# A change to a kernel

A Trainium2 kernel in raw Bass. Each change is traced through the code before it is run; then its result is given, and at the end why.

## The inputs

From the reference program:

~~~python
D_MODEL = 2048
BATCH = 1
SEQ = 256
DEPTH = 1
DEC_BATCH = 8
DEC_SEQ = 1
PAST_LEN = 2048
PAGE_SIZE = 128
D_RNN = D_MODEL
RNN_BLOCKS = 16
RNN_BW = D_RNN // RNN_BLOCKS
LRU_C = 8.0
CONV_W = 4
SSM_EXPAND = 2
D_SSM = SSM_EXPAND * D_MODEL
SSM_HEAD_DIM = 64
SSM_HEADS = D_SSM // SSM_HEAD_DIM
SSM_GROUPS = 8
SSM_STATE = 128
SSM_CHUNK = 128
D_XBC = D_SSM + 2 * SSM_GROUPS * SSM_STATE
MOE_GROUPS = 4
MOE_EXPERTS_PER_GROUP = 4
N_EXPERTS = MOE_GROUPS * MOE_EXPERTS_PER_GROUP
MOE_TOPK = 2
D_EXPERT = 512
EPS = 1e-6
IN_SIZES = (D_RNN, D_RNN, D_SSM, D_XBC, SSM_HEADS, D_MODEL, D_MODEL)
D_IN = sum(IN_SIZES)
IN_SPLITS = [int(v) for v in np.cumsum(IN_SIZES)[:-1]]
kernel_name = "griffin_ssd_hier_moe_step"
~~~

The reference program's inputs, by name, type and shape:

~~~text
x_prompt: float32 [1, 256, 2048]
x_sample: float32 [8, 1, 2048]
state_rglru_conv: float32 [1, 8, 3, 2048]
state_rglru_h: float32 [1, 8, 2048]
state_ssd_conv: float32 [1, 8, 3, 6144]
state_ssd_h: float32 [1, 8, 64, 64, 128]
norm_mix: float32 [1, 2048]
w_in: float32 [1, 2048, 18496]
conv_rnn_w: float32 [1, 4, 2048]
conv_rnn_b: float32 [1, 2048]
lru_wa: float32 [1, 16, 128, 128]
lru_ba: float32 [1, 16, 128]
lru_wx: float32 [1, 16, 128, 128]
lru_bx: float32 [1, 16, 128]
lru_lambda: float32 [1, 2048]
conv_ssd_w: float32 [1, 4, 6144]
conv_ssd_b: float32 [1, 6144]
dt_bias: float32 [1, 64]
a_log: float32 [1, 64]
d_skip: float32 [1, 64]
norm_ssd: float32 [1, 4096]
w_up_rnn: float32 [1, 2048, 2048]
w_up_ssd: float32 [1, 4096, 2048]
w_out: float32 [1, 2048, 2048]
norm_ffn: float32 [1, 2048]
w_route_group: float32 [1, 2048, 4]
b_route_group: float32 [1, 4]
w_route_expert: float32 [1, 2048, 16]
b_route_expert: float32 [1, 16]
w_exp_gate: float32 [1, 16, 2048, 512]
w_exp_up: float32 [1, 16, 2048, 512]
w_exp_down: float32 [1, 16, 512, 2048]
norm_final: float32 [2048]
~~~

## The kernel

This version passes the check below. Parts that the changes do not touch are left out, as marked.

~~~python
from contextlib import ExitStack
import concourse.bass as bass
from concourse import mybir
from concourse.alu_op_type import AluOpType as ALU
F32 = mybir.dt.float32
F32R = mybir.dt.float32r
ACT = mybir.ActivationFunctionType
AX = mybir.AxisListType
P = 128
D = 2048
ND = D // P
SEQ = 256
NB = 8
T = SEQ + NB
CH = 128
HEADS, HD, NS, GROUPS = 64, 64, 128, 8
HG = HEADS // GROUPS
D_SSM = HEADS * HD
D_XBC = D_SSM + 2 * GROUPS * NS
NX = D_XBC // P
# ... lines 21 to 23 left out
SLOTS = 64
# ... lines 25 to 31 left out
RX, RY, Z, XBC = 0, D, 2 * D, 2 * D + D_SSM
DT = XBC + D_XBC
GR = DT + HEADS
GS = GR + D
V_MIX, V_CRW, V_CRB, V_BA, V_BX = 0, 16, 80, 96, 112
V_LAM, V_NSSD, V_FFN, V_FIN, V_CSB, V_CSW = 128, 144, 176, 192, 208, 256
NV = V_CSW + TAPS * NX
FIRST = ND
RNN_N, BC_N, SSD_N, GATE_N, OUT_N = 4, 4, GROUPS, 4, 4
BC_SLAB, BC_ROUND = 12, 24
SSD_SLAB, SSD_ROUND = 16, 28
GATE_SLAB, GATE_ROUND = 40, 76
OUT_SLAB, OUT_ROUND = 48, 84
# ... lines 45 to 51 left out
class Events:
    def __init__(self, events, before=None, repeats=1):
# ... lines 54 to 61 left out
    def full(self, name, it=0):
        return it * len(self.events) + (self.start + self.index[name] + 1)
# ... lines 64 to 66 left out
SETUP = Events([("vec", 0), ("hr", 1), ("hs0", 2), ("hs1", 3), ("hs2", 0), ("ss1", 1), ("dt", 2),
# ... lines 68 to 79 left out
ROUND_EVENTS = MOE_END.end - ROUTE.end
# ... lines 81 to 86 stand in the diff
FINAL = Events([("ss3", 0)] + OUTT_EVENTS)
def wait_pos(eng, sem, value):
    if not (isinstance(value, int) and value <= 0):
        eng.wait_ge(sem, value)
def build_program(nc, a, o):
    w_in = a["w_in"][0].rearrange("(k p) n -> p k n", p=P)
    w_upr = a["w_up_rnn"][0].rearrange("(s k p) n -> s p k n", p=P, k=4)
    w_ups = a["w_up_ssd"][0].rearrange("(s k p) n -> s p k n", p=P, k=4)
    w_out = a["w_out"][0].rearrange("(k p) n -> p k n", p=P)
# ... lines 96 to 99 left out
    h1_dram = o["s_hs"][0].rearrange("b (t h) p n -> t (h p) b n", h=2)
# ... lines 101 to 112 stand in the diff
        hist_r = sb("hist_r", ND, 32)
        stash_r = sb("stash_r", ND, 27)
# ... lines 115 to 117 left out
        ident = sb("ident", P)
# ... lines 119 to 124 left out
        wts = sb("wts", 5, HEADS)
        dt_f = sb("dt_f", T)
# ... lines 127 to 137 stand in the diff
        cx = mixer.take("cx", 4, T)
        yv = cv[:, :, 0:T]
        with Scope() as s:
# ... lines 141 to 144 left out
            dtw = s.take("dtw", ND, HEADS)
            sm_u, sm_e, sm_r, sm_s, sm_p = [s.take(f"sm{k}", T) for k in range(5)]
            dt_b, a_neg, d_bc = s.take("dt_b", 1), s.take("a_neg", 1), s.take("d_bc", HEADS)
            dt_tok, tot, dg = s.take("dt_tok", 2, HEADS), s.take("tot", 2, HEADS), s.take("dg", 2, HEADS)
            lm = s.take("lm", 5, ND)
# ... lines 150 to 159 stand in the diff
            dm = [dm2[:, c, :, :] for c in range(2)]
# ... lines 161 to 172 left out
            hf = xd[3].rearrange("p (t n) -> p t n", n=NS)
# ... lines 174 to 192 stand in the diff
            wr = s.take("wr", ND, 20)
# ... lines 194 to 210 left out
        acc = [ctx.enter_context(nc.psum_tensor(f"acc{j}", [P, 512], F32)) for j in range(4)]
        side = [ctx.enter_context(nc.psum_tensor(f"side{j}", [P, 512], F32)) for j in range(4)]
        landed = [sem(f"chunk_landed{q}") for q in range(4)]
        tile_done = sem("tile_done")
        acc_free = [sem(f"acc_free{j}") for j in range(4)]
        side_full = sem("side_full")
        side_free = [sem(f"side_free{j}") for j in range(4)]
        barrier = sem("barrier")
        x_landed, small_landed = sem("x_landed"), sem("small_landed")
# ... lines 220 to 224 left out
        sq_ready, root_ready, xn_ready = sem("sq_ready"), sem("root_ready"), sem("xn_ready")
        xt_done = sem("xt_done")
# ... lines 227 to 231 left out
        m2_ready, mult_ready, gelu_ready, y_ready = (sem("m2_ready"), sem("mult_ready"), sem("gelu_ready"),
                                                     sem("y_ready"))
# ... lines 234 to 243 left out
        sg_ready, merged_ready, xtile_ready = sem("sg_ready"), sem("merged_ready"), sem("xtile_ready")
        wr_landed, member_ready, rounds_ready = sem("wr_landed"), sem("member_ready"), sem("rounds_ready")
# ... lines 246 to 251 stand in the diff
        hidh_ready, hidt_ready = sem("hidh_ready"), sem("hidt_ready")
# ... lines 253 to 258 left out
        def meet(eng, n):
            eng.drain().then_inc(barrier, 1)
# ... lines 261 to 275 stand in the diff
            xp_rows = a["x_prompt"][0].rearrange("(b p) n -> p b n", p=P)
            sp.dma_start(xtok0[:, 0:2, :], xp_rows).then_inc(x_landed, 16)
            sp.dma_start(xtok0[0:NB, 2, :], a["x_sample"][:, 0, :]).then_inc(x_landed, 16)
# ... lines 279 to 285 stand in the diff
                    sp.wait_ge(side_full, RNN.full("i3", i - 1))
# ... lines 287 to 304 stand in the diff
                    sp.dma_start(h1_dram[bass.ds(g * 4 + q, 1), :, :, :].squeeze(0), h_ring[:, q, :, :])\
                        .then_inc(h_stored[q], 16)
                sp.wait_ge(hf_ready, g + 1)
                sp.dma_start(hp_dram[:, bass.ds(g * 4, 4), :], hf[:, :, :]).then_inc(hf_stored, 16)
# ... lines 309 to 325 left out
            with sp.Fori(1, GROUPS) as g:
                ssd_load(g, g * 3 + (SSD_SLAB - 1), False)
# ... lines 328 to 338 stand in the diff
                             (row_r[0:24, :], o["s_cr"][0].rearrange("b k n -> (b k) n")),
                             (row_r[24:27, :], o["p_cr"][0, 0]),
                             (row_h[0:1, :], o["p_hr"][0]), (row_h[1:9, :], o["s_hr"][0])):
                sp.dma_start(dst, src).then_inc(stored, 16)
            sp.wait_ge(stored, 96)
# ... lines 344 to 352 stand in the diff
            sp.dma_start(br[:, 0:4], a["b_route_group"].broadcast_to([P, 4])).then_inc(wr_landed, 16)
            sp.dma_start(br[:, 4:20], a["b_route_expert"].broadcast_to([P, 16])).then_inc(wr_landed, 16)
            def moe_chunk(n, q, src):
                sp.wait_ge(lo_ready, n * 2 - 6)
                sp.dma_start(ring[:, q, :, :], src).then_inc(landed[q], 16)
# ... lines 358 to 363 left out
            def pair_load(n, i, skip):
                for k in range(skip, PAIR_CHUNKS):
                    q, e = k % 4, i * 2 + (1 if GATE1 <= k < DOWN0 or k >= DOWN1 else 0)
                    if k >= DOWN0:
                        src = d_src(e, q)
                    else:
                        src = e_src(w_gate if k // 4 in (GATE0 // 4, GATE1 // 4) else w_up, e, q)
# ... lines 371 to 391 left out
        def _(pe):
# ... lines 393 to 396 left out
            def k_chunk(slab, rnd, q, rhs):
                pe.wait_ge(landed[q], slab * 16 + 16)
                for j in range(4):
                    if q == 0:
                        wait_pos(pe, acc_free[j], rnd)
                    for k in range(4):
                        mm = pe.matmul(acc[j][:, 0:T], ring[:, q, k, j * P:(j + 1) * P], rhs[:, 4 * q + k, :],
                                       start=(q == 0 and k == 0), stop=(q == 3 and k == 3))
                    mm.then_inc(tile_done, 1)
            def k_slab(slab, rnd, rhs):
                for q in range(4):
                    k_chunk(slab, rnd, q, rhs)
            def row_chunk(slab, rnd, q, rhs):
                pe.wait_ge(landed[q], slab * 16 + 16)
                for j in range(4):
                    wait_pos(pe, acc_free[j], rnd + q)
                    for k in range(4):
# ... lines 414 to 419 stand in the diff
                for k in range(n):
# ... lines 421 to 426 stand in the diff
                n = min(P, NV - k * P)
                mm = pe.transpose(b[:, k * P:k * P + n], vrow[0:n, k, :], ident[0:n, 0:n])
# ... lines 429 to 433 left out
            for m in range(3):
                b = event(SETUP, f"hs{m}")
                for t in range(16):
# ... lines 437 to 456 stand in the diff
# ... lines 457 to 467 left out
            def gates(i, k, name):
                for j in range(4):
                    b = event(RNN, f"{name}{j}", i)
# ... lines 471 to 494 stand in the diff
# ... lines 495 to 499 left out
                def cs_rows(k):
                    b = event(SSD, f"cs{k}", g)
                    for m in range(2):
                        mm = pe.matmul(b[:, m * SEQ:(m + 1) * SEQ], sel[0:HEADS, 2 * k + m, :],
                                       cs_f[0:HEADS, :], start=True, stop=True)
# ... lines 505 to 510 stand in the diff
# ... lines 511 to 514 left out
                pe.transpose(b[0:NB, 3 * CH:4 * CH], ccur[:, SEQ:T], ident[:, :]).then_inc(side_full, 1)
# ... lines 516 to 586 left out
            for k in range(20):
                b = event(ROWS, f"row{k}")
                for m in range(4):
                    if k < 12:
                        mm = pe.transpose(b[0:27, m * P:(m + 1) * P], stash_s[:, 4 * k + m, :], ident[:, :])
                    elif k < 16:
                        mm = pe.transpose(b[0:27, m * P:(m + 1) * P], stash_r[:, 4 * (k - 12) + m, :], ident[:, :])
# ... lines 594 to 612 stand in the diff
# ... lines 613 to 765 left out
# ... lines 766 to 771 stand in the diff
                for j in range(4):
                    acc_wait(slab, j)
                    act.activation(xp[:, j, HIST:S0], acc[j][:, 0:SEQ], ACT.Copy)
                    act.activation(xp[:, j, S0:XPW].rearrange("p (b k) -> p b k", k=TAPS)[:, :, HIST],
                                   acc[j][:, SEQ:T], ACT.Copy).then_inc(acc_free[j], 1)
                act.drain().then_inc(xp_in, 1)
# ... lines 778 to 781 left out
            def root(table, name, n, it=0):
                act.wait_ge(side_full, table.full(name, it))
                act.activation(rs[:, :], side[table.bank[name]][:, 0:T], ACT.Sqrt, bias=eps[:, 0:1],
                               scale=1.0 / n).then_inc(side_free[table.bank[name]], 1)
# ... lines 786 to 813 left out
            for t in range(ND):
                act.wait_ge(tile_done, t + 1)
                act.activation(xT0[:, t, :], acc[t % 4][:, 0:T], ACT.Copy).then_inc(xt_done, 1)
# ... lines 817 to 822 stand in the diff
            act.activation(a_neg[0:HEADS, :], a_neg[0:HEADS, :], ACT.Exp).then_inc(act_step, 1)
            act.wait_ge(dve_step, 2)
            act.activation(sm_e[0:HEADS, :], sm_u[0:HEADS, :], ACT.Exp, scale=-1.0).then_inc(act_step, 1)
            act.wait_ge(dve_step, 3)
            act.activation(sd_f[0:HEADS, 0:NB], sm_r[0:HEADS, SEQ:T], ACT.Exp).then_inc(act_step, 1)
# ... lines 828 to 835 stand in the diff
                    act.activation(ge[:, j, :], acc[j][:, 0:T], ACT.Gelu_apprx_tanh).then_inc(acc_free[j], 1)
                act.drain().then_inc(gelu_ready, 1)
                for name, dst, col in (("r", gr, V_BA), ("i", gi, V_BX)):
                    for j in range(4):
# ... lines 840 to 860 stand in the diff
                    act.wait_ge(side_full, SSD.full("y1", g - 1))
# ... lines 862 to 890 left out
            with act.Fori(1, GROUPS) as g:
# ... lines 892 to 897 stand in the diff
                for j in range(4):
                    acc_wait(slab, j)
# ... lines 900 to 909 stand in the diff
# ... lines 910 to 978 left out
        def _(dve):
            def acc_wait(slab, q, j):
                dve.wait_ge(tile_done, slab * 16 + (FIRST + 4 * q + j + 1))
            def free(table, name):
                return side_free[table.bank[name]]
# ... lines 984 to 990 stand in the diff
                    return vec[:, bass.ds(w_col + (k * w_step + j), 1)]
                for j in range(4):
                    dve.tensor_scalar(cv[:, j, :], xp[:, j, 0:CVW], tap(0, j), vec[:, bass.ds(b_col + j, 1)],
                                      ALU.mult, ALU.add)
                for k in (1, 2):
                    dve.drain()
                    for j in range(4):
# ... lines 998 to 1003 stand in the diff
                    dve.scalar_tensor_tensor(
                        cx[:, j, SEQ:T],
                        xp[:, j, S0:XPW].rearrange("p (b k) -> p b k", k=TAPS)[:, :, HIST], tap(3, j),
                        cvs(j), ALU.mult, ALU.add)
                dve.drain().then_inc(conv_done, 1)
            def cvs(j):
                return cv[:, j, S0:CVW:TAPS]
            def add_round(slab, q, dst):
                for j in range(4):
# ... lines 1013 to 1018 stand in the diff
                dve.drain()
                for t in range(n):
                    dve.scalar_tensor_tensor(dst[:, t, :], src[:, t, :], gain(t), rs[:, :], ALU.mult, ALU.mult)
# ... lines 1022 to 1048 left out
            dve.drain()
# ... lines 1050 to 1057 stand in the diff
                     sm_p[:, 0:ND], 1)
            dve.tensor_scalar(c8[:, 0, :], lm[:, 2, :], -8.0, None, ALU.mult)
            dve.tensor_scalar(c8[:, 1, :], lm[:, 2, :], 8.0, None, ALU.mult)
            dve.wait_ge(side_full, SETUP.full("dt"))
# ... lines 1062 to 1092 left out
            dve.wait_ge(act_step, 5)
# ... lines 1094 to 1113 stand in the diff
                dve.tensor_tensor(gi[:, :, :], gi[:, :, :], gm[:, :, :], ALU.mult)
                dve.tensor_tensor(gs[:, :, :], ga[:, :, SEQ:T], hist_r[:, bass.ds(i * 4, 4), 24:32], ALU.mult)
                dve.drain()
                wait_pos(dve, h_stashed, i)
                for j in range(4):
                    dve.tensor_tensor_scan(hh[:, j, 0:SEQ], ga[:, j, 0:SEQ], gi[:, j, 0:SEQ], 0.0,
# ... lines 1120 to 1140 stand in the diff
                                  mask[:, :].unsqueeze(1).broadcast_to([P, 2, CH]), ALU.mult)\
# ... lines 1142 to 1226 left out
            for q in range(4):
# ... lines 1228 to 1233 stand in the diff
            dve.drain().then_inc(merged_ready, 1)
            for n in range(4):
# ... lines 1236 to 1254 stand in the diff
            def tt(out, x, y, op):
# ... lines 1256 to 1433 left out
        def _(pool):
# ... lines 1435 to 1443 left out
# ... lines 1444 to 1452 stand in the diff
                pool.tensor_copy(xp[:, :, S0:XPW].rearrange("p t (b k) -> p t b k", k=TAPS)[:, :, :, 0:HIST],
                                 src.rearrange("p t (b k) -> p t b k", k=HIST)).then_inc(hist_in, 1)
# ... lines 1455 to 1462 left out
            def rnn(i):
                t4 = bass.ds(i * 4, 4)
                hist(i, hist_r[:, t4, 0:24])
                stash(i, stash_r[:, t4, :])
                pool.wait_ge(y_ready, i + 1)
                pool.tensor_copy(stash_h[:, t4, :], hh[:, :, SEQ - 1:T]).then_inc(h_stashed, 1)
# ... lines 1469 to 1471 left out
            with pool.Fori(0, BC_N) as i:
                t4 = bass.ds(i * 4 + 32, 4)
# ... lines 1474 to 1479 stand in the diff
                if not first:
                    pool.wait_ge(side_full, SSD.full("sd", g - 1))
# ... lines 1482 to 1554 left out
~~~

## The check

Each version is built for the chip and then run in the instruction-level simulator with its race detector on. The run must end, and the outputs must be finite and agree with the reference within bounds. A version can fail by a data race, a semaphore race, a deadlock, NaN or inf, wrong values, a read of memory that it has not written, or a refusal by the build. The simulator fills memory that was never written with NaN and refuses most reads of bytes that still belong to an earlier tile.

## Change 1, to the kernel above

~~~diff
--- before.py
+++ after.py
@@ -81,6 +81,9 @@
 ROUND_BANK = [x - y for x, y in zip(MOE_END.bank_end, ROUTE.bank_end)]
 GATE0, UP0, GATE1, UP1, DOWN0, DOWN1 = range(0, 24, 4)
 PAIR_CHUNKS = 24
+DENSE_TURNS = 4
+DENSE_AHEAD = DENSE_TURNS // 2
+NO_SPLIT = 4 * (GATE_SLAB - SSD_SLAB)
 TURNS = 6
 AHEAD = TURNS // 2
 ROUND_CHUNKS = PAIRS * PAIR_CHUNKS
@@ -101,12 +104,17 @@
     hp_dram = o["p_hs"][0, 0].rearrange("(t h) p n -> (h p) t n", h=2)
     lru_w = [a[n][0].rearrange("t c d -> c t d") for n in ("lru_wa", "lru_wx")]
     with ExitStack() as ctx:
-        def sb(name, *free):
-            return ctx.enter_context(nc.sbuf_tensor(name, [P, *free], F32))
+        class Scope(ExitStack):
+            def take(self, name, *free, dt=F32):
+                return self.enter_context(nc.sbuf_tensor(name, [P, *free], dt))
+        def sb(name, *free, dt=F32):
+            return ctx.enter_context(nc.sbuf_tensor(name, [P, *free], dt))
         def sem(name):
             return ctx.enter_context(nc.semaphore(name))
         ring = sb("ring", 4, 4, 512)
-        big = sb("big", 3 * ND * T)
+        with Scope() as s:
+            big = s.take("big", 3 * ND * T)
+        rnn_r, ssd_r, bc_r = [sb(n, ND, T, dt=F32R) for n in ("rnn_r", "ssd_r", "bc_r")]
         part = [big[:, k * ND * T:(k + 1) * ND * T] for k in range(3)]
         acc_rnn, acc_ssd, bc = [p.rearrange("p (t n) -> p t n", n=T) for p in part]
         vec = sb("vec", NV)
@@ -127,11 +135,13 @@
         cs_f = sb("cs_f", SEQ)
         sd_f = sb("sd_f", 2 * NB)
         rs = sb("rs", T)
-        class Scope(ExitStack):
-            def take(self, name, *free, dt=F32):
-                return self.enter_context(nc.sbuf_tensor(name, [P, *free], dt))
+        def weight_parts(scope, name, turns):
+            return list(zip(*[(scope.take(f"{name}_h{k}", 2, 512, dt=F32R),
+                               scope.take(f"{name}_l{k}", 2, 512, dt=F32R)) for k in range(turns)]))
+        with Scope() as s:
+            xn = s.take("xn", ND, T)
         norm = Scope()
-        xn = norm.take("xn", ND, T)
+        xn_r = norm.take("xn_r", ND, T, dt=F32R)
         mixer = Scope()
         xp = mixer.take("xp", 4, XPW)
         cv = mixer.take("cv", 4, CVW)
@@ -150,10 +160,12 @@
         xtok0 = big[:, ND * T:ND * T + 3 * D].rearrange("p (b n) -> p b n", n=D)
         xT0 = acc_rnn
         with Scope() as s:
-            gr, gi, ga, gt, gm, hh, ge, yr = [s.take(n, 4, T) for n in
-                                              ("gr", "gi", "ga", "gt", "gm", "hh", "ge", "yr")]
+            gr, gi, ga, gt, gm, hh, ge = [s.take(n, 4, T) for n in ("gr", "gi", "ga", "gt", "gm", "hh", "ge")]
+            yr_h, yr_l = s.take("yr_h", 4, T, dt=F32R), s.take("yr_l", 4, T, dt=F32R)
             lruw = s.take("lruw", 2, 4, P)
             gs = s.take("gs", 4, NB)
+            parts_rnn = weight_parts(s, "rnn", DENSE_TURNS)
+        xn_h, xn_l = xn_r, ssd_r
         with Scope() as s:
             sz, yn = s.take("sz", 4, T), s.take("yn", 4, T)
             dm2 = s.take("dm2", 2, HG, CH)
@@ -174,19 +186,22 @@
             sd = s.take("sd", 4, 2 * NB)
             xdt_s, ys = s.take("xdt_s", 4, NB), s.take("ys", 4, NB)
             cur_cs, cur_w, cur_d = s.take("cur_cs", 2, HG), s.take("cur_w", 5, HG), s.take("cur_d", 4)
+        mixer.close()
+        tail = Scope()
+        parts_out = weight_parts(tail, "out", DENSE_TURNS)
         with Scope() as s:
             row_s, row_r, row_h = s.take("row_s", D_XBC), s.take("row_r", D), s.take("row_h", D)
             g1, g2 = s.take("g1", 4, T), s.take("g2", 4, T)
-        mixer.close()
+        gate_h, gate_l = bc_r, xn_r
         with Scope() as s:
             xtok = s.take("xtok", 3, D)
             xtile = s.take("xtile", 3, 512)
+        tail.close()
         xres = bc
         sq2 = acc_rnn
         norm.close()
         with Scope() as s:
-            w_l, w_h = zip(*[(s.take(f"w_l{k}", 2, 512, dt=F32R), s.take(f"w_h{k}", 2, 512, dt=F32R))
-                             for k in range(TURNS)])
+            w_h, w_l = weight_parts(s, "moe", TURNS)
             xg_h, xg_l = s.take("xg_h", ND, P, dt=F32R), s.take("xg_l", ND, P, dt=F32R)
             hid_h, hid_l = s.take("hid_h", 4, P, dt=F32R), s.take("hid_l", 4, P, dt=F32R)
             y_h, y_l = s.take("y_h", D, dt=F32R), s.take("y_l", D, dt=F32R)
@@ -246,6 +261,9 @@
         moe_consts, xt_ready, route_exp = sem("moe_consts"), sem("xt_ready"), sem("route_exp")
         pick_ready, spread_ready = sem("pick_ready"), sem("spread_ready")
         hi_ready, lo_ready = sem("hi_ready"), sem("lo_ready")
+        dense_high, dense_low = sem("dense_high"), sem("dense_low")
+        first_half_used = sem("first_half_used")
+        xn_high, xn_split, xn_whole = sem("xn_high"), sem("xn_split"), sem("xn_whole")
         moe_used = sem("moe_used")
         xgh_ready, xg_ready = sem("xgh_ready"), sem("xg_ready")
         hgate_ready, hid_ready = sem("hgate_ready"), sem("hid_ready")
@@ -261,15 +279,19 @@
             eng.wait_ge(barrier, ENG * n)
         @block.sync
         def _(sp):
-            def chunk(slab, q, src):
-                if not (isinstance(slab, int) and slab == 0):
+            def chunk(slab, q, src, split=None):
+                if isinstance(slab, int) and slab == 0:
+                    pass
+                elif split is None:
                     sp.wait_ge(tile_done, (slab - 1) * 16 + (FIRST + 4 * q + 4))
+                else:
+                    sp.wait_ge(dense_low, slab * 8 + (2 * q - 6 - 2 * split))
                 sp.dma_start(ring[:, q, :, :], src).then_inc(landed[q], 16)
-            def k_chunk(slab, q, w, col):
-                chunk(slab, q, w[:, 4 * q:4 * q + 4, bass.ds(col, 512)])
-            def row_chunk(slab, q, w, i):
+            def k_chunk(slab, q, w, col, split=None):
+                chunk(slab, q, w[:, 4 * q:4 * q + 4, bass.ds(col, 512)], split)
+            def row_chunk(slab, q, w, i, split=None):
                 chunk(slab, q, w[bass.ds(i, 1), :, :, 512 * q:512 * q + 512].squeeze(0)
-                      if not isinstance(i, int) else w[i, :, :, 512 * q:512 * q + 512])
+                      if not isinstance(i, int) else w[i, :, :, 512 * q:512 * q + 512], split)
             def e_chunk(slab, q, w, e):
                 chunk(slab, q, w[bass.ds(e, 1), :, 4 * q:4 * q + 4, :].squeeze(0)
                       if not isinstance(e, int) else w[e, :, 4 * q:4 * q + 4, :])
@@ -279,7 +301,7 @@
             sp.dma_start(dtw[:, :, :], w_in[:, :, DT:DT + HEADS]).then_inc(dtw_landed, 16)
             def rnn_load(i, slab, up):
                 for q in range(4):
-                    k_chunk(slab, q, w_in, i * 512 + RX)
+                    k_chunk(slab, q, w_in, i * 512 + RX, 0)
                 if isinstance(i, int) and i == 0:
                     sp.wait_ge(barrier, ENG * 1)
                 else:
@@ -287,18 +309,18 @@
                 for k in range(2):
                     sp.dma_start(lruw[:, k, :, :], lru_w[k][:, bass.ds(i * 4, 4), :]).then_inc(lru_landed, 16)
                 for q in range(4):
-                    k_chunk(slab + 1, q, w_in, i * 512 + RY)
+                    k_chunk(slab + 1, q, w_in, i * 512 + RY, 0)
                 if up:
                     for q in range(4):
-                        row_chunk(slab + 2, q, w_upr, i - 1)
+                        row_chunk(slab + 2, q, w_upr, i - 1, 0)
             rnn_load(0, 0, False)
             with sp.Fori(1, RNN_N) as i:
                 rnn_load(i, i * 3 - 1, True)
             for q in range(4):
-                row_chunk(BC_SLAB - 1, q, w_upr, RNN_N - 1)
+                row_chunk(BC_SLAB - 1, q, w_upr, RNN_N - 1, 0)
             with sp.Fori(0, BC_N) as i:
                 for q in range(4):
-                    k_chunk(i + BC_SLAB, q, w_in, i * 512 + (XBC + D_SSM))
+                    k_chunk(i + BC_SLAB, q, w_in, i * 512 + (XBC + D_SSM), 0)
             def store_states(g):
                 for q in range(4):
                     sp.wait_ge(h_new, g * 4 + (q + 1))
@@ -328,11 +350,17 @@
             for q in range(4):
                 row_chunk(GATE_SLAB - 1, q, w_ups, GROUPS - 1)
             store_states(GROUPS - 1)
-            with sp.Fori(0, GATE_N) as j:
+            for q in range(4):
+                k_chunk(GATE_SLAB, q, w_in, GR)
+            with sp.Fori(0, GATE_N - 1) as j:
                 for q in range(4):
-                    k_chunk(j * 2 + GATE_SLAB, q, w_in, j * 512 + GR)
+                    k_chunk(j * 2 + (GATE_SLAB + 1), q, w_in, j * 512 + GS, NO_SPLIT)
                 for q in range(4):
-                    k_chunk(j * 2 + (GATE_SLAB + 1), q, w_in, j * 512 + GS)
+                    k_chunk(j * 2 + (GATE_SLAB + 2), q, w_in, j * 512 + (GR + 512), NO_SPLIT)
+            for q in range(4):
+                k_chunk(OUT_SLAB - 1, q, w_in, GS + 512 * (GATE_N - 1), NO_SPLIT)
+            for q in range(4):
+                k_chunk(OUT_SLAB, q, w_out, 0, NO_SPLIT)
             sp.wait_ge(rows_ready, 1)
             for src, dst in ((row_s[0:24, :], o["s_cs"][0].rearrange("b k n -> (b k) n")),
                              (row_s[24:27, :], o["p_cs"][0, 0]),
@@ -344,9 +372,9 @@
             sp.wait_ge(barrier, ENG * 4)
             sp.dma_start(xtok[:, 0:2, :], xp_rows).then_inc(x_landed, 16)
             sp.dma_start(xtok[0:NB, 2, :], a["x_sample"][:, 0, :]).then_inc(x_landed, 16)
-            with sp.Fori(0, OUT_N) as j:
+            with sp.Fori(1, OUT_N) as j:
                 for q in range(4):
-                    k_chunk(j + OUT_SLAB, q, w_out, j * 512)
+                    k_chunk(j + OUT_SLAB, q, w_out, j * 512, NO_SPLIT)
             sp.wait_ge(barrier, ENG * 5)
             sp.dma_start(wr[:, :, 0:4], a["w_route_group"][0].rearrange("(k p) n -> p k n", p=P)).then_inc(wr_landed, 16)
             sp.dma_start(wr[:, :, 4:20], a["w_route_expert"][0].rearrange("(k p) n -> p k n", p=P)).then_inc(wr_landed, 16)
@@ -414,6 +442,36 @@
                         mm = pe.matmul(acc[j][:, 0:T], ring[:, q, k, j * P:(j + 1) * P], rhs[:, k, :],
                                        start=(k == 0), stop=(k == 3))
                     mm.then_inc(tile_done, 1)
+            def split_chunk(slab, rnd, q, parts, x_h, x_l, row=False, skipped=0):
+                w_h, w_l = parts
+                t0 = 0 if row else 4 * q
+                def product(j, half):
+                    turn = (2 * q + half) % DENSE_TURNS
+                    for k in range(2):
+                        t, c = t0 + 2 * half + k, slice(j * P, (j + 1) * P)
+                        start = half == 0 and k == 0 and (q == 0 or row)
+                        stop = half == 1 and k == 1 and (row or q == 3)
+                        pe.matmul(acc[j][:, 0:T], w_h[turn][:, k, c], x_h[:, t, :], start=start, stop=False)
+                        pe.matmul(acc[j][:, 0:T], w_l[turn][:, k, c], x_h[:, t, :], start=False, stop=False)
+                        mm = pe.matmul(acc[j][:, 0:T], w_h[turn][:, k, c], x_l[:, t, :], start=False, stop=stop)
+                    if half == 1:
+                        mm.then_inc(tile_done, 1)
+                    elif j == 3:
+                        mm.then_inc(first_half_used, 1)
+                low_count = slab * 8 + (2 * q + 1 - 2 * skipped)
+                if row:
+                    pe.wait_ge(dense_low, low_count + 1)
+                    for j in range(4):
+                        wait_pos(pe, acc_free[j], rnd + q)
+                        product(j, 0)
+                        product(j, 1)
+                else:
+                    for half in range(2):
+                        pe.wait_ge(dense_low, low_count + half)
+                        for j in range(4):
+                            if half == 0 and q == 0:
+                                wait_pos(pe, acc_free[j], rnd)
+                            product(j, half)
             def norm_sum(table, name, squares, n, count):
                 pe.wait_ge(sq_ready, count)
                 b = event(table, name)
@@ -421,6 +479,14 @@
                     mm = pe.matmul(b[:, 0:T], ones[:, :], squares[:, k, :], start=(k == 0), stop=(k == n - 1))
                 mm.then_inc(side_full, 1)
             pe.wait_ge(consts, 4)
+            pe.wait_ge(x_landed, 32)
+            for t in range(ND):
+                j = t % 4
+                wait_pos(pe, xt_done, t - 3)
+                for b2, n in ((0, P), (1, P), (2, NB)):
+                    mm = pe.transpose(acc[j][:, b2 * P:b2 * P + n], xtok0[0:n, b2, t * P:(t + 1) * P],
+                                      ident[0:n, 0:n])
+                mm.then_inc(tile_done, 1)
             pe.wait_ge(small_landed, 16 * 18)
             b = event(SETUP, "vec")
             for k in range(4):
@@ -437,20 +503,12 @@
                     c = (16 * m + t) * P
                     mm = pe.transpose(b[:, 24 * t:24 * t + 24], hrow_s[0:24, c:c + P], ident[0:24, 0:24])
                 mm.then_inc(side_full, 1)
-            pe.wait_ge(x_landed, 32)
-            for t in range(ND):
-                j = t % 4
-                wait_pos(pe, xt_done, t - 3)
-                for b2, n in ((0, P), (1, P), (2, NB)):
-                    mm = pe.transpose(acc[j][:, b2 * P:b2 * P + n], xtok0[0:n, b2, t * P:(t + 1) * P],
-                                      ident[0:n, 0:n])
-                mm.then_inc(tile_done, 1)
             norm_sum(SETUP, "ss1", sq, ND, 1)
             pe.wait_ge(xn_ready, 1)
             pe.wait_ge(dtw_landed, 16)
             b = event(SETUP, "dt")
             for k in range(ND):
-                mm = pe.matmul(b[0:HEADS, 0:T], dtw[:, k, :], xn[:, k, :], start=(k == 0), stop=(k == ND - 1))
+                mm = pe.matmul(b[0:HEADS, 0:T], dtw[:, k, :], xT0[:, k, :], start=(k == 0), stop=(k == ND - 1))
             mm.then_inc(side_full, 1)
             pe.wait_ge(tok_ready, 1)
             b = event(SETUP, "dtt")
@@ -471,24 +529,29 @@
                     pe.matmul(b[:, 0:T], lruw[:, k, j, :], cx[:, j, :], start=True, stop=True)\
                         .then_inc(side_full, 1)
             def rnn(i, slab, rnd, up):
-                k_slab(slab, rnd, xn)
-                k_slab(slab + 1, rnd + 1, xn)
+                for k in range(2):
+                    for q in range(4):
+                        split_chunk(slab + k, rnd + k, q, parts_rnn, xn_h, xn_l)
                 pe.wait_ge(conv_done, i + 1)
                 pe.wait_ge(lru_landed, i * 32 + 32)
                 gates(i, 0, "r")
+                if up:
+                    pe.wait_ge(y_ready, i)
+                    split_chunk(slab + 2, rnd + 2, 0, parts_rnn, yr_h, yr_l, row=True)
                 gates(i, 1, "i")
                 if up:
-                    pe.wait_ge(y_ready, i)
-                    for q in range(4):
-                        row_chunk(slab + 2, rnd + 2, q, yr)
+                    for q in range(1, 4):
+                        split_chunk(slab + 2, rnd + 2, q, parts_rnn, yr_h, yr_l, row=True)
+            pe.wait_ge(xn_split, 1)
             rnn(0, 0, 0, False)
             with pe.Fori(1, RNN_N) as i:
                 rnn(i, i * 3 - 1, i * 6 - 4, True)
             pe.wait_ge(y_ready, RNN_N)
             for q in range(4):
-                row_chunk(BC_SLAB - 1, BC_ROUND - 4, q, yr)
+                split_chunk(BC_SLAB - 1, BC_ROUND - 4, q, parts_rnn, yr_h, yr_l, row=True)
             with pe.Fori(0, BC_N) as i:
-                k_slab(i + BC_SLAB, i + BC_ROUND, xn)
+                for q in range(4):
+                    split_chunk(i + BC_SLAB, i + BC_ROUND, q, parts_rnn, xn_h, xn_l)
             meet(pe, 2)
             def ssd(g, slab, rnd, up):
                 pe.wait_ge(cur_ready, g * 4 + 3)
@@ -505,6 +568,7 @@
                     mm.then_inc(side_full, 1)
                 cs_rows(0)
                 cs_rows(1)
+                pe.wait_ge(xn_whole, 1)
                 k_chunk(slab, rnd, 0, xn)
                 cs_rows(2)
                 cs_rows(3)
@@ -594,19 +658,22 @@
                     else:
                         mm = pe.transpose(b[0:9, m * P:(m + 1) * P], stash_h[:, 4 * (k - 16) + m, :], ident[:, :])
                 mm.then_inc(side_full, 1)
+            pe.wait_ge(xn_split, 2)
             with pe.Fori(0, GATE_N) as j:
-                k_slab(j * 2 + GATE_SLAB, j * 2 + GATE_ROUND, xn)
-                k_slab(j * 2 + (GATE_SLAB + 1), j * 2 + (GATE_ROUND + 1), xn)
+                for k in range(2):
+                    for q in range(4):
+                        split_chunk(j * 2 + (GATE_SLAB + k), j * 2 + (GATE_ROUND + k), q, parts_out,
+                                    gate_h, gate_l, skipped=NO_SPLIT)
             meet(pe, 4)
             with pe.Fori(0, OUT_N) as j:
                 for q in range(3):
-                    k_chunk(j + OUT_SLAB, j + OUT_ROUND, q, acc_rnn)
+                    split_chunk(j + OUT_SLAB, j + OUT_ROUND, q, parts_out, rnn_r, ssd_r, skipped=NO_SPLIT)
                 pe.wait_ge(xtile_ready, j + 1)
                 for m in range(4):
                     for b2, n in ((0, P), (1, P), (2, NB)):
                         pe.matmul(acc[m][:, b2 * P:b2 * P + n], xtile[0:n, b2, m * P:(m + 1) * P],
                                   ident[0:n, 0:n], start=False, stop=False)
-                k_chunk(j + OUT_SLAB, j + OUT_ROUND, 3, acc_rnn)
+                split_chunk(j + OUT_SLAB, j + OUT_ROUND, 3, parts_out, rnn_r, ssd_r, skipped=NO_SPLIT)
             meet(pe, 5)
             norm_sum(ROUTE, "ss2", sq2, ND, 2)
             pe.wait_ge(xn_ready, 2)
@@ -766,6 +833,16 @@
         def _(act):
             def acc_wait(slab, j):
                 act.wait_ge(tile_done, slab * 16 + (FIRST + 12 + j + 1))
+            def dense_highs(parts, slab, ks, skipped=0):
+                for k in ks:
+                    act.wait_ge(landed[k % 4], slab * 16 + (16 * (k // 4) + 16))
+                    for half in range(2):
+                        if half == 0:
+                            wait_pos(act, first_half_used, slab * 4 + (k - DENSE_AHEAD + 1 - skipped))
+                        else:
+                            act.wait_ge(tile_done, slab * 16 + (FIRST + 4 * (k - DENSE_AHEAD) + 4))
+                        act.activation(parts[0][(2 * k + half) % DENSE_TURNS][:, :, :],
+                                       ring[:, k % 4, 2 * half:2 * half + 2, :], ACT.Copy).then_inc(dense_high, 1)
             def pad_in(c, slab):
                 wait_pos(act, conv_done, c)
                 wait_pos(act, stash_done, c)
@@ -817,6 +894,9 @@
             act.wait_ge(xt_done, ND)
             squares(sq, xT0, 1)
             root(SETUP, "ss1", D)
+            act.wait_ge(xn_ready, 1)
+            for k in range(4):
+                act.activation(xn_h[:, 4 * k:4 * k + 4, :], xT0[:, 4 * k:4 * k + 4, :], ACT.Copy).then_inc(xn_high, 1)
             act.wait_ge(dve_step, 1)
             act.activation(lm[:, 1, :], lm[:, 0, :], ACT.Exp, scale=-1.0).then_inc(act_step, 1)
             act.wait_ge(small_landed, 16 * 18)
@@ -828,8 +908,12 @@
             act.wait_ge(dve_step, 4)
             act.activation(wts[:, 2:5, :], wts[:, 2:5, :], ACT.Exp).then_inc(act_step, 1)
             meet(act, 1)
-            def rnn(i, slab):
+            def highs(slab, ks):
+                dense_highs(parts_rnn, slab, ks)
+            def rnn(i, slab, up):
+                highs(slab, range(2, 6))
                 pad_in(i, slab)
+                highs(slab, range(6, 10) if up else range(6, 8))
                 wait_pos(act, y_ready, i)
                 for j in range(4):
                     acc_wait(slab + 1, j)
@@ -840,21 +924,38 @@
                         act.wait_ge(side_full, RNN.full(f"{name}{j}", i))
                         act.activation(dst[:, j, :], side[j][:, 0:T], ACT.Sigmoid,
                                        bias=vec[:, bass.ds(i * 4 + (col + j), 1)]).then_inc(side_free[j], 1)
+                    if up and name == "r":
+                        highs(slab, range(10, 11))
                 act.drain().then_inc(gates_ready, 1)
                 for j in range(4):
                     act.activation(ga[:, j, :], gr[:, j, :], ACT.Exp, scale=c8[:, 0, bass.ds(i * 4 + j, 1)])
+                if up:
+                    highs(slab, range(11, 12))
                 for j in range(4):
                     act.activation(gt[:, j, :], gr[:, j, :], ACT.Tanh, scale=c8[:, 1, bass.ds(i * 4 + j, 1)])
                 act.drain().then_inc(decay_ready, 1)
                 act.wait_ge(m2_ready, i + 1)
-                act.activation(gm[:, :, :], gm[:, :, :], ACT.Sqrt, scale=2.0).then_inc(mult_ready, 1)
-            rnn(0, 0)
+                act.activation(gm[:, :, :], gm[:, :, :], ACT.Sqrt).then_inc(mult_ready, 1)
+                highs(slab, range(12, 14) if up else range(8, 10))
+            highs(0, range(2))
+            rnn(0, 0, False)
             with act.Fori(1, RNN_N) as i:
-                rnn(i, i * 3 - 1)
-            with act.Fori(0, BC_N) as i:
-                pad_in(i + RNN_N, i + BC_SLAB)
+                rnn(i, i * 3 - 1, True)
+            highs(BC_SLAB - 1, range(2, 6))
+            def silu_bc(i):
                 act.wait_ge(conv_done, i + (RNN_N + 1))
                 act.activation(bc[:, bass.ds(i * 4, 4), :], cx[:, :, :], ACT.Silu).then_inc(bc_ready, 1)
+            highs(BC_SLAB, range(2, 6))
+            pad_in(RNN_N, BC_SLAB)
+            with act.Fori(1, BC_N - 1) as i:
+                highs(i + BC_SLAB, range(2, 4))
+                silu_bc(i - 1)
+                highs(i + BC_SLAB, range(4, 6))
+                pad_in(i + RNN_N, i + BC_SLAB)
+            highs(BC_SLAB + BC_N - 1, range(2, 4))
+            silu_bc(BC_N - 2)
+            pad_in(BC_N - 1 + RNN_N, BC_SLAB + BC_N - 1)
+            silu_bc(BC_N - 1)
             meet(act, 2)
             def ssd(g, slab, first):
                 if not first:
@@ -892,6 +993,11 @@
                 ssd(g, g * 3 + (SSD_SLAB - 1), False)
             meet(act, 3)
             states_stored(act)
+            for k in range(4):
+                act.activation(gate_h[:, 4 * k:4 * k + 4, :], xn[:, 4 * k:4 * k + 4, :], ACT.Copy).then_inc(xn_high, 1)
+            def highs(slab, ks):
+                dense_highs(parts_out, slab, ks, NO_SPLIT)
+            highs(GATE_SLAB, range(2))
             for k in range(1, 20, 2):
                 rows_out(act, k)
             def sigmoids(slab, dst):
@@ -900,10 +1006,15 @@
                     act.activation(dst[:, j, :], acc[j][:, 0:T], ACT.Sigmoid).then_inc(acc_free[j], 1)
                 act.drain().then_inc(sg_ready, 1)
             with act.Fori(0, GATE_N) as j:
+                highs(j * 2 + GATE_SLAB, range(2, 6))
                 act.wait_ge(merged_ready, j + 1)
                 sigmoids(j * 2 + GATE_SLAB, g1)
+                highs(j * 2 + (GATE_SLAB + 1), range(2, 6))
                 sigmoids(j * 2 + (GATE_SLAB + 1), g2)
             meet(act, 4)
+            with act.Fori(0, OUT_N - 1) as j:
+                highs(j + OUT_SLAB, range(2, 6))
+            highs(OUT_SLAB + OUT_N - 1, range(2, 4))
             meet(act, 5)
             squares(sq2, xres, 2)
             root(ROUTE, "ss2", D)
@@ -984,7 +1095,7 @@
             def evac(table, name, it, dst, src):
                 dve.wait_ge(side_full, table.full(name, it))
                 dve.tensor_copy(dst, src).then_inc(free(table, name), 1)
-            def conv(c, w_col, w_step, b_col):
+            def conv(c, w_col, w_step, b_col, between=None):
                 dve.wait_ge(xp_in, c + 1)
                 dve.wait_ge(hist_in, c + 1)
                 def tap(k, j):
@@ -998,6 +1109,8 @@
                         dve.scalar_tensor_tensor(cv[:, j, :], xp[:, j, k:k + CVW], tap(k, j), cv[:, j, :],
                                                  ALU.mult, ALU.add)
                 dve.drain()
+                if between is not None:
+                    between()
                 for j in range(4):
                     dve.scalar_tensor_tensor(cx[:, j, 0:SEQ], xp[:, j, 3:3 + SEQ], tap(3, j), cv[:, j, 0:SEQ],
                                              ALU.mult, ALU.add)
@@ -1013,6 +1126,14 @@
                     acc_wait(slab, q, j)
                     dve.tensor_tensor(dst[:, 4 * q + j, :], dst[:, 4 * q + j, :], acc[j][:, 0:T], ALU.add)\
                         .then_inc(acc_free[j], 1)
+            def dense_lows(parts, slab, ks, skipped=0):
+                w_h, w_l = parts
+                for k in ks:
+                    for half in range(2):
+                        turn = (2 * k + half) % DENSE_TURNS
+                        dve.wait_ge(dense_high, slab * 8 + (2 * k + half + 1 - 2 * skipped))
+                        dve.tensor_tensor(w_l[turn][:, :, :], ring[:, k % 4, 2 * half:2 * half + 2, :],
+                                          w_h[turn][:, :, :].bitcast(F32), ALU.subtract).then_inc(dense_low, 1)
             def norm_scale(count, src, dst, gain, n=ND, root=root_ready):
                 dve.wait_ge(root, count)
                 dve.reciprocal(rs[:, :], rs[:, :])
@@ -1050,8 +1171,13 @@
             dve.wait_ge(small_landed, 16 * 18)
             dve.tensor_copy(d_col[0:HD, :], d_bc[0:HD, 0:HEADS:2])
             dve.tensor_copy(d_col[HD:P, :], d_bc[HD:P, 1:HEADS:2])
-            norm_scale(1, xT0, xn, lambda t: vec[:, V_MIX + t:V_MIX + t + 1])
+            norm_scale(1, xT0, xT0, lambda t: vec[:, V_MIX + t:V_MIX + t + 1])
             dve.drain().then_inc(xn_ready, 1)
+            for k in range(4):
+                dve.wait_ge(xn_high, k + 1)
+                dve.tensor_tensor(xn_l[:, 4 * k:4 * k + 4, :], xT0[:, 4 * k:4 * k + 4, :],
+                                  xn_h[:, 4 * k:4 * k + 4, :].bitcast(F32), ALU.subtract)
+            dve.drain().then_inc(xn_split, 1)
             dve.tensor_scalar(lm[:, 4, :], vec[:, V_LAM:V_LAM + ND], -1.0, None, ALU.mult)
             dve.drain()
             softplus(lm[:, 2, :], lm[:, 4, :], lm[:, 0, :], lm[:, 1, :], lm[:, 2, :], lm[:, 3, :],
@@ -1094,20 +1220,29 @@
             for k, c in ((2, 0), (3, 0), (4, 1)):
                 dve.tensor_tensor(wts[:, k, :], wts[:, k, :], dt_tok[:, c, :], ALU.mult)
             meet(dve, 1)
+            def lows(slab, ks):
+                dense_lows(parts_rnn, slab, ks)
             def rnn(i, slab, up):
-                conv(i, i * 4 + V_CRW, ND, i * 4 + V_CRB)
+                lows(slab, range(2, 6))
+                conv(i, i * 4 + V_CRW, ND, i * 4 + V_CRB, lambda: lows(slab, range(6, 7)))
+                lows(slab, range(7, 10) if up else range(7, 8))
                 if up:
                     add_round(slab + 2, 0, acc_rnn)
+                    lows(slab, range(10, 11))
+                    add_round(slab + 2, 1, acc_rnn)
+                    lows(slab, range(11, 12))
                 dve.wait_ge(decay_ready, i + 1)
-                dve.tensor_scalar(gr[:, :, :], gt[:, :, :], 1.0, None, ALU.add)
-                dve.drain()
-                dve.reciprocal(gr[:, :, :], gr[:, :, :])
-                dve.drain()
-                dve.tensor_tensor(gm[:, :, :], gt[:, :, :], gr[:, :, :], ALU.mult)
-                dve.drain().then_inc(m2_ready, 1)
+                dve.tensor_tensor(gr[:, :, :], ga[:, :, :], ga[:, :, :], ALU.mult)
+                dve.drain()
+                dve.scalar_tensor_tensor(gm[:, :, :], gr[:, :, :], 1.0, gt[:, :, :], ALU.add, ALU.mult)\
+                    .then_inc(m2_ready, 1)
                 dve.tensor_tensor(gi[:, :, :], gi[:, :, :], cx[:, :, :], ALU.mult)
                 if up:
-                    add_round(slab + 2, 1, acc_rnn)
+                    add_round(slab + 2, 2, acc_rnn)
+                lows(slab, range(12, 13) if up else range(8, 9))
+                if up:
+                    add_round(slab + 2, 3, acc_rnn)
+                lows(slab, range(13, 14) if up else range(9, 10))
                 dve.wait_ge(mult_ready, i + 1)
                 dve.memset(gm[:, :, 0:1], 1.0)
                 dve.drain()
@@ -1120,21 +1255,33 @@
                                            ALU.mult, ALU.add)
                 dve.tensor_tensor(hh[:, :, SEQ:T], gs[:, :, :], gi[:, :, SEQ:T], ALU.add)
                 dve.drain()
-                if up:
-                    add_round(slab + 2, 2, acc_rnn)
-                    add_round(slab + 2, 3, acc_rnn)
                 dve.wait_ge(gelu_ready, i + 1)
-                dve.tensor_tensor(yr[:, :, :], hh[:, :, :], ge[:, :, :], ALU.mult).then_inc(y_ready, 1)
+                dve.tensor_tensor(gm[:, :, :], hh[:, :, :], ge[:, :, :], ALU.mult)
+                dve.drain()
+                dve.tensor_copy(yr_h[:, :, :], gm[:, :, :])
+                dve.drain()
+                dve.tensor_tensor(yr_l[:, :, :], gm[:, :, :], yr_h[:, :, :].bitcast(F32), ALU.subtract)\
+                    .then_inc(y_ready, 1)
+            lows(0, range(2))
             rnn(0, 0, False)
             with dve.Fori(1, RNN_N) as i:
                 rnn(i, i * 3 - 1, True)
             for q in range(4):
                 add_round(BC_SLAB - 1, q, acc_rnn)
-            conv(RNN_N, V_CSW + 32, NX, V_CSB + 32)
-            with dve.Fori(1, BC_N) as i:
+                lows(BC_SLAB - 1, range(q + 2, q + 3))
+            lows(BC_SLAB, range(2, 6))
+            conv(RNN_N, V_CSW + 32, NX, V_CSB + 32, lambda: lows(BC_SLAB, range(6, 7)))
+            def b_and_c(i, last):
+                lows(i + BC_SLAB, range(3, 4) if last else range(3, 6))
                 dve.wait_ge(bc_ready, i)
-                conv(i + RNN_N, i * 4 + (V_CSW + 32), NX, i * 4 + (V_CSB + 32))
+                conv(i + RNN_N, i * 4 + (V_CSW + 32), NX, i * 4 + (V_CSB + 32),
+                     None if last else lambda: lows(i + BC_SLAB, range(6, 7)))
+            with dve.Fori(1, BC_N - 1) as i:
+                b_and_c(i, False)
+            b_and_c(BC_N - 1, True)
             meet(dve, 2)
+            dve.tensor_tensor(xn[:, :, :], xn_h[:, :, :].bitcast(F32), xn_l[:, :, :].bitcast(F32), ALU.add)
+            dve.drain().then_inc(xn_whole, 1)
             def ssd(g, slab, up):
                 dve.wait_ge(side_full, SSD.full("G", g))
                 dve.tensor_tensor(gtm[:, :, :], side[0][:, 0:2 * CH].rearrange("p (c l) -> p c l", c=2),
@@ -1228,6 +1375,14 @@
                 add_round(GATE_SLAB - 1, q, acc_ssd)
             meet(dve, 3)
             states_stored(dve)
+            for k in range(4):
+                dve.wait_ge(xn_high, k + 5)
+                dve.tensor_tensor(gate_l[:, 4 * k:4 * k + 4, :], xn[:, 4 * k:4 * k + 4, :],
+                                  gate_h[:, 4 * k:4 * k + 4, :].bitcast(F32), ALU.subtract)
+            dve.drain().then_inc(xn_split, 1)
+            def lows(slab, ks):
+                dense_lows(parts_out, slab, ks, NO_SPLIT)
+            lows(GATE_SLAB, range(2))
             for k in range(0, 20, 2):
                 rows_out(dve, k)
             dve.drain()
@@ -1236,19 +1391,31 @@
                 dve.wait_ge(side_free[n], ROWS.bank_end[n])
             dve.drain().then_inc(rows_ready, 1)
             with dve.Fori(0, GATE_N) as j:
+                t4 = bass.ds(j * 4, 4)
+                lows(j * 2 + GATE_SLAB, range(2, 6))
                 dve.wait_ge(sg_ready, j * 2 + 1)
-                ar, asd = acc_rnn[:, bass.ds(j * 4, 4), :], acc_ssd[:, bass.ds(j * 4, 4), :]
-                dve.tensor_tensor(ar, ar, g1[:, :, :], ALU.mult)
+                dve.tensor_tensor(g1[:, :, :], acc_rnn[:, t4, :], g1[:, :, :], ALU.mult)
+                lows(j * 2 + (GATE_SLAB + 1), range(2, 6))
                 dve.wait_ge(sg_ready, j * 2 + 2)
-                dve.tensor_tensor(g2[:, :, :], asd, g2[:, :, :], ALU.mult)
-                dve.drain()
-                dve.tensor_tensor(ar, ar, g2[:, :, :], ALU.add).then_inc(merged_ready, 1)
+                dve.tensor_tensor(g2[:, :, :], acc_ssd[:, t4, :], g2[:, :, :], ALU.mult)
+                dve.drain()
+                dve.tensor_tensor(g1[:, :, :], g1[:, :, :], g2[:, :, :], ALU.add)
+                dve.drain()
+                dve.tensor_copy(rnn_r[:, t4, :], g1[:, :, :])
+                dve.drain()
+                dve.tensor_tensor(ssd_r[:, t4, :], g1[:, :, :], rnn_r[:, t4, :].bitcast(F32), ALU.subtract)\
+                    .then_inc(merged_ready, 1)
             meet(dve, 4)
-            with dve.Fori(0, OUT_N) as j:
+            def projected(j):
                 for m in range(4):
                     acc_wait(j + OUT_SLAB, 3, m)
                     dve.tensor_copy(xres[:, bass.ds(j * 4 + m, 1), :].squeeze(1), acc[m][:, 0:T])\
                         .then_inc(acc_free[m], 1)
+            with dve.Fori(0, OUT_N - 1) as j:
+                lows(j + OUT_SLAB, range(2, 6))
+                projected(j)
+            lows(OUT_SLAB + OUT_N - 1, range(2, 4))
+            projected(OUT_N - 1)
             meet(dve, 5)
             norm_scale(GROUPS + 2, xres, xn, lambda t: vec[:, V_FFN + t:V_FFN + t + 1])
             dve.drain().then_inc(xn_ready, 1)
@@ -1444,9 +1611,9 @@
             pool.affine_select(out=mask[:, :], in_=mask[:, :], compare_op=ALU.is_ge, fill=0.0, base=0,
                                pattern=[[1, P]], channel_multiplier=-1).then_inc(consts, 1)
             pool.drain().then_inc(consts, 1)
-            pool.wait_ge(xn_ready, 1)
+            pool.wait_ge(xn_split, 1)
+            pool.wait_ge(side_full, SETUP.full("dt"))
             pool.memset(acc_rnn[:, :, :], 0.0)
-            pool.memset(acc_ssd[:, :, :], 0.0)
             meet(pool, 1)
             def hist(c, src):
                 wait_pos(pool, conv_done, c)
@@ -1474,6 +1641,8 @@
                 hist(i + RNN_N, hist_s[:, t4, 0:24])
                 stash(i + RNN_N, stash_s[:, t4, :])
             meet(pool, 2)
+            pool.wait_ge(xn_whole, 1)
+            pool.memset(acc_ssd[:, :, :], 0.0)
             pool.tensor_copy(selb[0:NB, :, :], ident[0:NB, 0:NB].unsqueeze(2).broadcast_to([NB, NB, P]))
             def ssd(g, first):
                 t4 = bass.ds(g * 4, 4)
~~~

### Trace

1. Hunks in order.
- Constants: DENSE_TURNS=4, DENSE_AHEAD=2, NO_SPLIT=96.
- `big` closes and `rnn_r`, `ssd_r`, `bc_r` (F32R) take its bytes; `xn_r` likewise over `xn`.
- RNN scope: `yr` becomes `yr_h`/`yr_l`, plus `parts_rnn`. Tail: `mixer.close()` moves up, plus `parts_out`; MoE parts are reordered.
- Semaphores: dense_high, dense_low, first_half_used, xn_high, xn_split, xn_whole.
- SP: ring reuse waits on dense_low; the first and last gate slabs are taken out of the loop and slab 48 is loaded early.
- PE: `split_chunk`, x transposes earlier, dt reads `xT0`.
- ACT and DVE: `dense_highs`/`dense_lows`, new RNN gate arithmetic, interleaving.
- Pool: the memset of `acc_ssd` moves after meet 2.

2. Aliases at setup. DVE scales `xT0` in place and increments xn_ready after a drain. ACT copies to `xn_h` (xn bytes), DVE subtracts into `xn_l` (part 1), PE runs dt from `xT0`. Can Pool's memset of part 0 cut in? It waits `xn_split` 1 (DVE done, and ACT through xn_high 4) and `side_full, SETUP.full("dt")` (PE done). Closed. Part 1 held `xtok0`, whose transposes ended before xt_done 16.

3. PE now transposes x before "vec". The sixteen tile_done increments remain first, so FIRST=16 holds. Each waits xt_done from ACT. ACT's lines 786 to 813 are left out; nothing printed makes ACT wait for a side event before that loop.

4. Turns. Global chunk c=4*slab+k uses turns (2c, 2c+1)%4, so c reuses c-2. The high of half 0 waits first_half_used c-1, which is c-2's increment (one per chunk at j==3). Half 1 waits tile_done 16+4(c-2)+4, all four tiles of c-2. DVE's low waits dense_high 2c+half+1, inheriting both. PE waits dense_low 2c+1+half, or 2c+2 for rows. Closed.

5. Ring. SP waits `slab * 8 + (2 * q - 6 - 2 * split)`; for slab 2, q=0 this is 10 = both lows of chunk 4. That low followed ACT's read, so both readers are done. Slab 16 waits for tile_done of slab 15, which implies the lows. Slab 40 waits tile_done of 39; slab 41, q=0 waits 328-6-192=130, the lows of the 65th split chunk. Slabs 16 to 39 are 24*4=96 chunks, so NO_SPLIT is right.

6. Chunk coverage. ACT: 0-1; rnn(0) 2-7, 8-9; rnn(1), slab 2: 10-13, 14-17, 18, 19, 20-21; rnn(3), slab 8, ends at 45. Then 46-49, 50-53; i=1: 54-57; i=2: 58-61; last 62-63. DVE: the same through 45, then 46-49, 50-53, 54 inside conv, 55-57, 58, 59-61, 62, 63. Both end at 64. Gate and out: 0-1, then four per slab, last two at slab 51. Equal.

7. Cycle in rnn(1), local k? High 6 needs k4 used; k4 needs acc_free 3 from `pad_in`, already past. High 8 needs k6, whose low runs inside conv before conv_done. High 9 needs k7's low, issued after conv_done without ACT's help beyond high 7. Gelu frees round 4; PE does gates r and row k8; ACT's high 10 needs k8. Gates i need only ACT's r sigmoids. Row k9 needs add_round 0, which DVE issued after low 9. High 11 needs k9; DVE reaches low 11 after add_round 1 and before decay_ready, and ACT issues high 11 before the Tanh that decay_ready needs. High 12 follows m2_ready and Sqrt; m2_ready is already incremented. Row k11 needs low 11 and add_round 2. High 13 needs k11. No cycle.

8. B and C. Slab 11: high 47 needs chunk 45, which needs add_round 0; DVE does that before low 46. Conv 4 holds low 54; ACT issues high 54 after pad_in(4), before `silu_bc(0)`. Low 55 follows conv_done. High 56 follows silu and needs 54 used. In the last trip high 63 needs 61, whose low is in trip 2. Silu waits conv_done 5,6,7,8. Closed.

9. Arithmetic. With y=8x, ga=e^-y and gt=tanh y; (ga²+1)*gt = 1-ga², and the old 2t/(1+t) is the same value, so dropping scale=2.0 is right. gr and gm are separated by a drain. The y product goes to `gm`, drain, `yr_h`, drain, `yr_l`. Are PE reads of old yr finished? add_round 3 waited for row chunk 3 earlier. Products hh, lh, hl are accumulated; only ll is lost.

10. PSUM. A K slab starts at q=0, half 0, k=0, after acc_free; stop is at q=3, half 1, k=1. Row chunks start and stop each. Readers wait for tile_done, attached to each tile's last matmul. In the out slabs the fp32 xtile matmuls have start=False inside the open group, so the accumulate bits stay. Closed.

11. After meet 2, DVE adds xn_h+xn_l in place into `xn`, drains, increments xn_whole; PE waits it before `k_chunk(slab, rnd, 0, xn)`. Pool waits it before clearing part 1. Does DVE's first `acc_ssd` add at g=1 follow the memset? DVE's conv waits hist_in from later Pool copies. The Trainium skill says each Q7 core starts N+1 only after its share of N, and completion joins all eight cores, so that increment covers the memset. Parts of Pool's ssd are left out.

12. Gates. ACT copies xn into `bc_r` after meet 3; DVE writes gate_l over xn quarter by quarter after xn_high 5..8; PE waits xn_split 2. g1/g2 feed `rnn_r`/`ssd_r` at t4 only after those quarters of acc_rnn/acc_ssd are read, with drains. ACT rewrites g1 after merged_ready, attached to DVE's last read. Slab 41 needs sigmoids of slab 40, issued before highs of 41's second half. `xres` overwrites bc_r only after meet 4. `parts_out` lies on SSD bytes, written after `states_stored`.

13. Early slab 48: SP waits only for lows of slab 47, which need no row store. Row stores end before the xtok load. The DVE low for chunk 49,1 needs slab 48 k3, which needs only xtile and low 3. Projected(j) then frees slab 49. Closed.

14. Space. `parts_rnn` adds 32,768 bytes and the yr split 4,224. RNN scope: 29,568+8,448+4,096+128+32,768=75,008. With mixer 13,488, xn 16,896 and the printed permanent tensors 94,016 the sum is 199,408. Left-out permanents (`hist_s`, `stash_h`, masks and others) add roughly 7.5 KB against about 208 KiB usable. The deciding lines are left out, so the total cannot be formed; the margin is thin. Tail: 82,176 without mixer, smaller than 88,496.

15. Legality. Every F32R operand of PE is written by ACT or DVE under an F32R name; low inputs are bitcast to F32; all start at partition 0. MoE's reordered parts still put turn 0 and 1 on the old xn bytes, with highs among them as before.

16. No fault follows from the printed lines. The riskiest new access is PE's read of a reused turn, closed by `pe.wait_ge(dense_low, low_count + half)` together with ACT's first_half_used and tile_done waits. The remaining doubts are the SBUF total and unseen setup lines; the forecast is a pass.

Verdict before the run: it passes the check (chance of passing: 77 in 100).

### Result

The version passed the check.

## Why change 1 passed

A near version read memory that it had not written, or went out of bounds:

~~~text
RuntimeError: Attempt to read data for sbuf tensor xn (id: 28) accessed memory that's potentially conflicting with
  - xn_r (line 109, 
~~~

From that version to this one (the hunks that bear on the fault; 10 others are left out):

~~~diff
--- before.py
+++ after.py
@@ -1158,5 +1177,5 @@
                 dve.wait_ge(xn_high, k + 1)
                 dve.tensor_tensor(xn_l[:, 4 * k:4 * k + 4, :], xT0[:, 4 * k:4 * k + 4, :],
-                                  xn[:, 4 * k:4 * k + 4, :], ALU.subtract)
+                                  xn_h[:, 4 * k:4 * k + 4, :].bitcast(F32), ALU.subtract)
             dve.drain().then_inc(xn_split, 1)
             dve.tensor_scalar(lm[:, 4, :], vec[:, V_LAM:V_LAM + ND], -1.0, None, ALU.mult)
@@ -1249,17 +1268,18 @@
                 rnn(i, i * 3 - 1, True)
             for q in range(4):
+                add_round(BC_SLAB - 1, q, acc_rnn)
                 lows(BC_SLAB - 1, range(q + 2, q + 3))
-                add_round(BC_SLAB - 1, q, acc_rnn)
             lows(BC_SLAB, range(2, 6))
-            conv(RNN_N, V_CSW + 32, NX, V_CSB + 32)
+            conv(RNN_N, V_CSW + 32, NX, V_CSB + 32, lambda: lows(BC_SLAB, range(6, 7)))
             def b_and_c(i, last):
-                lows(i + BC_SLAB, range(2, 4) if last else range(2, 6))
+                lows(i + BC_SLAB, range(3, 4) if last else range(3, 6))
                 dve.wait_ge(bc_ready, i)
-                conv(i + RNN_N, i * 4 + (V_CSW + 32), NX, i * 4 + (V_CSB + 32))
+                conv(i + RNN_N, i * 4 + (V_CSW + 32), NX, i * 4 + (V_CSB + 32),
+                     None if last else lambda: lows(i + BC_SLAB, range(6, 7)))
             with dve.Fori(1, BC_N - 1) as i:
                 b_and_c(i, False)
             b_and_c(BC_N - 1, True)
             meet(dve, 2)
-            dve.tensor_tensor(xn[:, :, :], xn[:, :, :], acc_ssd, ALU.add)
+            dve.tensor_tensor(xn[:, :, :], xn_h[:, :, :].bitcast(F32), xn_l[:, :, :].bitcast(F32), ALU.add)
             dve.drain().then_inc(xn_whole, 1)
             def ssd(g, slab, up):
@@ -1359,5 +1379,5 @@
                 dve.wait_ge(xn_high, k + 5)
                 dve.tensor_tensor(gate_l[:, 4 * k:4 * k + 4, :], xn[:, 4 * k:4 * k + 4, :],
-                                  bc[:, 4 * k:4 * k + 4, :], ALU.subtract)
+                                  gate_h[:, 4 * k:4 * k + 4, :].bitcast(F32), ALU.subtract)
             dve.drain().then_inc(xn_split, 1)
             def lows(slab, ks):
@@ -1384,5 +1404,5 @@
                 dve.tensor_copy(rnn_r[:, t4, :], g1[:, :, :])
                 dve.drain()
-                dve.tensor_tensor(ssd_r[:, t4, :], g1[:, :, :], acc_rnn[:, t4, :], ALU.subtract)\
+                dve.tensor_tensor(ssd_r[:, t4, :], g1[:, :, :], rnn_r[:, t4, :].bitcast(F32), ALU.subtract)\
                     .then_inc(merged_ready, 1)
             meet(dve, 4)
~~~

The riskiest place is the sharing of bytes under two names. `xn` is closed and `xn_r` takes its bytes; `xn_h` is `xn_r`. ACT writes the high part under `xn_h`, so DVE must read it under that name. The passing subtraction does so with `xn_h[:, 4 * k:4 * k + 4, :].bitcast(F32)`.

The near version read `xn[:, 4 * k:4 * k + 4, :]` there. Its message names a read of `xn` conflicting with `xn_r`. The rule comes from the check: most reads of bytes that belong to another tile are refused, this one among them, even if the values are the intended ones. The subtraction before `xn_split` is likely the read that was met first. The later sum, with `xn` and `acc_ssd` as inputs, broke the same rule.

Two more reads had the same form: `bc` after ACT wrote `gate_h` (`bc_r`), and `acc_rnn` after DVE wrote `rnn_r`. All four instructions now read those bytes under the writer's name with a bitcast.

The old name becomes readable again only through a write: DVE writes the sum to `xn` and drains into `xn_whole`. PE and Pool wait for that, so `k_chunk(slab, rnd, 0, xn)` and the later `gate_h` copy read bytes written as `xn`, and the memset of `acc_ssd` follows the last read of `xn_l`.

The trace in hindsight. The forecast was right. Steps 2 and 11 closed the order of the accesses but spoke of bytes, not of the name that owns them. Step 15 came nearest, with "low inputs are bitcast to F32", but took it as a question of dtype and never tested it against the refusal of another tile's bytes, which is what the near version met. Steps 4 to 8 recount correctly: 64 split chunks before slab 16, and 130 lows for slab 41. Two details are loose, and neither changes a conclusion. Step 3 says that each x transpose waits for `xt_done`, but `wait_pos(pe, xt_done, t - 3)` emits no wait for the first four. Step 12 puts `parts_out` on SSD bytes, but `mixer.close()` now stands before `tail`, so it begins on the 13,488 mixer bytes, whose tensors `xp`, `cv` and `cx` have no later use in the printed lines, and only the rest lies on SSD bytes.

The pass settles step 14, which rested on left-out tensors: the SBUF total fits. It also settles, for the simulator, step 3's left-out ACT lines and step 11's unseen parts of Pool's `ssd`. Nothing here was run on a chip.

To carry over. When a change lays a second tensor name over live bytes, check for each read that it uses the name under which those bytes were last written, besides checking that a wait orders it after the write.
